# Loading expert 1's gate/up weights block by block in the first expert pair: SP transfers and the PE waits on them

A Trainium2 kernel in raw Bass, reviewed for correctness before it was run.

## The reference

~~~python
import jax, jax.numpy as jnp
from jax import lax
import numpy as np
D_MODEL = 1024
BATCH = 1
SEQ = 256
DEPTH = 1
DEC_BATCH = 8
DEC_SEQ = 1
PAST_LEN = 2048
PAGE_SIZE = 128
GLA_HEADS = 4
GLA_KEY_WIDTH = D_MODEL // 2
GLA_VAL_WIDTH = D_MODEL
GLA_DK = GLA_KEY_WIDTH // GLA_HEADS
GLA_DV = GLA_VAL_WIDTH // GLA_HEADS
GLA_GATE_RANK = 16
GLA_GATE_TAU = 16.0
GLA_CHUNK = 64
RG_WIDTH = D_MODEL
RG_BLOCKS = 8
RG_BLOCK_W = RG_WIDTH // RG_BLOCKS
CONV_W = 4
RG_C = 8.0
N_BRANCH = 2
N_IN = 2 * GLA_KEY_WIDTH + 2 * GLA_VAL_WIDTH + GLA_GATE_RANK + RG_WIDTH + N_BRANCH * D_MODEL
N_EXPERTS = 32
TOP_K = 4
D_EXPERT = D_MODEL
SWIGLU_LIMIT = 7.0
SWIGLU_ALPHA = 1.702
MOE_BLOCK = 128
DEEPNORM_ALPHA = (2.0 * DEPTH) ** 0.25
DEEPNORM_BETA = (8.0 * DEPTH) ** -0.25
LN_EPS = 1e-5
kernel_name = 'gla_rglru_moe_deepnorm_step'
def _layernorm(x, g, b):
    xf = x.astype(jnp.float32)
    mu = jnp.mean(xf, axis=-1, keepdims=True)
    var = jnp.mean(jnp.square(xf - mu), axis=-1, keepdims=True)
    return ((xf - mu) * lax.rsqrt(var + LN_EPS) * g.astype(jnp.float32) + b.astype(jnp.float32)).astype(x.dtype)
def _gla(q, k, v, log_a, s0):
    n_b, s_len, n_h, _ = q.shape
    dv = v.shape[-1]
    c = min(GLA_CHUNK, s_len)
    n_chunks = -(-s_len // c)
    pad = n_chunks * c - s_len
    def to_chunks(t):
        t = jnp.pad(t, ((0, 0), (0, pad), (0, 0), (0, 0)))
        return t.reshape(n_b, n_chunks, c, n_h, t.shape[-1]).transpose(1, 0, 3, 2, 4)
    mask = jnp.tril(jnp.ones((c, c), dtype=bool))
    def step(state, chunk):
        qc, kc, vc, gc = chunk
        b = jnp.cumsum(gc, axis=2)
        b_last = b[:, :, -1:, :]
        q_e = qc * jnp.exp(b)
        k_e = kc * jnp.exp(-b)
        scores = jnp.where(mask, jnp.einsum('bhtd,bhsd->bhts', q_e, k_e), 0.0)
        o = jnp.einsum('bhts,bhsv->bhtv', scores, vc) + jnp.einsum('bhtd,bhdv->bhtv', q_e, state)
        state = jnp.exp(b_last)[:, :, 0, :, None] * state + jnp.einsum('bhsd,bhsv->bhdv', kc * jnp.exp(b_last - b), vc)
        return state, o
    s_final, o = lax.scan(step, s0, (to_chunks(q), to_chunks(k), to_chunks(v), to_chunks(log_a)))
    o = o.transpose(1, 0, 3, 2, 4).reshape(n_b, n_chunks * c, n_h, dv)[:, :s_len]
    return o, s_final
def _rglru_scan(a, bx, h0):
    def combine(l, r):
        a_l, b_l = l
        a_r, b_r = r
        return a_l * a_r, a_r * b_l + b_r
    a_cum, h = lax.associative_scan(combine, (a, bx), axis=1)
    h = h + a_cum * h0[:, None, :]
    return h, h[:, -1]
def _token_mixers(x, s_gla, h0, conv_buf, w_in, gla_w_a2, gla_b_a, gla_norm_g, rg_conv_w, rg_conv_b,
                  rg_w_a, rg_b_a, rg_w_x, rg_b_x, rg_lambda, b_merge, w_branch, w_o):
    f32 = jnp.float32
    n_b, s_len, _ = x.shape
    proj = jnp.einsum('bsd,dn->bsn', x, w_in)
    cuts = (GLA_KEY_WIDTH, 2 * GLA_KEY_WIDTH, 2 * GLA_KEY_WIDTH + GLA_VAL_WIDTH,
            2 * GLA_KEY_WIDTH + 2 * GLA_VAL_WIDTH, 2 * GLA_KEY_WIDTH + 2 * GLA_VAL_WIDTH + GLA_GATE_RANK,
            2 * GLA_KEY_WIDTH + 2 * GLA_VAL_WIDTH + GLA_GATE_RANK + RG_WIDTH)
    q, k, v, g_out, a_low, xr, merge = jnp.split(proj, cuts, axis=-1)
    q = q.astype(f32).reshape(n_b, s_len, GLA_HEADS, GLA_DK) * (GLA_DK ** -0.5)
    k = k.astype(f32).reshape(n_b, s_len, GLA_HEADS, GLA_DK)
    v = v.astype(f32).reshape(n_b, s_len, GLA_HEADS, GLA_DV)
    log_a = jax.nn.log_sigmoid((a_low @ gla_w_a2 + gla_b_a).astype(f32)) / GLA_GATE_TAU
    o, s_gla_new = _gla(q, k, v, log_a.reshape(n_b, s_len, GLA_HEADS, GLA_DK), s_gla.astype(f32))
    mu = jnp.mean(o, axis=-1, keepdims=True)
    var = jnp.mean(jnp.square(o - mu), axis=-1, keepdims=True)
    o = (o - mu) * lax.rsqrt(var + LN_EPS) * gla_norm_g.astype(f32).reshape(GLA_HEADS, GLA_DV)
    o = o.reshape(n_b, s_len, GLA_VAL_WIDTH) * jax.nn.silu(g_out.astype(f32))
    conv_in = jnp.concatenate([conv_buf.astype(xr.dtype), xr], axis=1)
    xc = rg_conv_b.astype(f32) + sum(conv_in[:, j:j + s_len].astype(f32) * rg_conv_w[j].astype(f32)
                                     for j in range(CONV_W))
    conv_new = conv_in[:, s_len:]
    xb = xc.reshape(n_b, s_len, RG_BLOCKS, RG_BLOCK_W)
    r = jax.nn.sigmoid(jnp.einsum('bsnc,ncd->bsnd', xb, rg_w_a.astype(f32)).reshape(n_b, s_len, RG_WIDTH) + rg_b_a)
    i = jax.nn.sigmoid(jnp.einsum('bsnc,ncd->bsnd', xb, rg_w_x.astype(f32)).reshape(n_b, s_len, RG_WIDTH) + rg_b_x)
    log_a_rg = -RG_C * r * jax.nn.softplus(-rg_lambda.astype(f32))
    a = jnp.exp(log_a_rg)
    bx = jnp.sqrt(-jnp.expm1(2.0 * log_a_rg)) * (i * xc)
    h, h_new = _rglru_scan(a, bx, h0.astype(f32))
    gate_gla, gate_rg = jnp.split(jax.nn.sigmoid((merge + b_merge).astype(f32)), N_BRANCH, axis=-1)
    merged = (gate_gla * jnp.einsum('bsv,vd->bsd', o.astype(x.dtype), w_branch[0])
              + gate_rg * jnp.einsum('bsv,vd->bsd', h.astype(x.dtype), w_branch[1]))
    out = jnp.einsum('bsd,de->bse', merged.astype(x.dtype), w_o)
    return out, s_gla_new, h_new, conv_new
def _moe(x2d, router_w, router_b, moe_w_gu, moe_b_gu, moe_w_down, moe_b_down):
    f32 = jnp.float32
    n_tok, d = x2d.shape
    m = n_tok * TOP_K
    logits = jnp.dot(x2d.astype(f32), router_w.astype(f32)) + router_b.astype(f32)
    top_val, top_idx = lax.top_k(logits, TOP_K)
    top_w = jax.nn.softmax(top_val, axis=-1)
    flat_e = top_idx.reshape(-1).astype(jnp.int32)
    flat_tok = jnp.repeat(jnp.arange(n_tok, dtype=jnp.int32), TOP_K)
    flat_w = top_w.reshape(-1)
    order = jnp.argsort(flat_e)
    e_sorted = flat_e[order]
    counts = jnp.bincount(flat_e, length=N_EXPERTS).astype(jnp.int32)
    padded = (counts + MOE_BLOCK - 1) // MOE_BLOCK * MOE_BLOCK
    start_sorted = jnp.cumsum(counts) - counts
    ends_pad = jnp.cumsum(padded)
    start_pad = ends_pad - padded
    dest = start_pad[e_sorted] + jnp.arange(m, dtype=jnp.int32) - start_sorted[e_sorted]
    n_blocks = -(-m // MOE_BLOCK) + N_EXPERTS
    n_rows = n_blocks * MOE_BLOCK
    row_tok = jnp.full((n_rows,), n_tok, jnp.int32).at[dest].set(flat_tok[order])
    row_w = jnp.zeros((n_rows,), f32).at[dest].set(flat_w[order])
    block_e = jnp.minimum(jnp.searchsorted(ends_pad, jnp.arange(n_blocks, dtype=jnp.int32) * MOE_BLOCK, side='right'),
                          N_EXPERTS - 1)
    x_pad = jnp.concatenate([x2d, jnp.zeros((1, d), x2d.dtype)], axis=0)
    def expert_block(args):
        e, tok = args
        xb = x_pad[tok]
        hgu = xb @ moe_w_gu[e] + moe_b_gu[e]
        gate, up = hgu[:, :D_EXPERT], hgu[:, D_EXPERT:]
        gate = jnp.minimum(gate, SWIGLU_LIMIT)
        up = jnp.clip(up, -SWIGLU_LIMIT, SWIGLU_LIMIT)
        act = (up + 1.0) * gate * jax.nn.sigmoid(SWIGLU_ALPHA * gate)
        return act @ moe_w_down[e] + moe_b_down[e]
    out = lax.map(expert_block, (block_e, row_tok.reshape(n_blocks, MOE_BLOCK)))
    y = jnp.zeros((n_tok + 1, d), f32).at[row_tok].add(row_w[:, None] * out.reshape(n_rows, d).astype(f32))
    return y[:n_tok].astype(x2d.dtype)
def _decoder_layer(x, s_gla, h0, conv_buf, ln1_g, ln1_b, w_in, gla_w_a2, gla_b_a, gla_norm_g, rg_conv_w,
                   rg_conv_b, rg_w_a, rg_b_a, rg_w_x, rg_b_x, rg_lambda, b_merge, w_branch, w_o, ln2_g, ln2_b,
                   router_w, router_b, moe_w_gu, moe_b_gu, moe_w_down, moe_b_down):
    mix, s_gla_new, h_new, conv_new = _token_mixers(
        x, s_gla, h0, conv_buf, w_in, gla_w_a2, gla_b_a, gla_norm_g, rg_conv_w, rg_conv_b,
        rg_w_a, rg_b_a, rg_w_x, rg_b_x, rg_lambda, b_merge, w_branch, w_o)
    x = _layernorm(DEEPNORM_ALPHA * x + mix, ln1_g, ln1_b)
    n_b, s_len, d = x.shape
    ffn = _moe(x.reshape(n_b * s_len, d), router_w, router_b, moe_w_gu, moe_b_gu, moe_w_down, moe_b_down)
    x = _layernorm(DEEPNORM_ALPHA * x + ffn.reshape(n_b, s_len, d), ln2_g, ln2_b)
    return x, s_gla_new, h_new, conv_new
def setup_inputs(seed: int = 0) -> dict:
    key = jax.random.key(seed)
    ks = jax.random.split(key, 32)
    f32 = jnp.float32
    L, D, E, F = DEPTH, D_MODEL, N_EXPERTS, D_EXPERT
    def nrm(k, shape, scale):
        return jax.random.normal(k, shape, f32) * scale
    u = jax.random.uniform(ks[17], (L, RG_WIDTH), f32, 0.9, 0.999)
    s = u ** (1.0 / RG_C)
    rg_lambda = jnp.log(s) - jnp.log1p(-s)
    return {
        'x_prompt': nrm(ks[0], (BATCH, SEQ, D), 1.0),
        'x_sample': nrm(ks[1], (DEC_BATCH, DEC_SEQ, D), 1.0),
        'state_gla': nrm(ks[2], (L, DEC_BATCH, GLA_HEADS, GLA_DK, GLA_DV), 0.1),
        'state_rglru': nrm(ks[3], (L, DEC_BATCH, RG_WIDTH), 0.5),
        'state_conv': nrm(ks[4], (L, DEC_BATCH, CONV_W - 1, RG_WIDTH), 1.0),
        'ln1_g': 1.0 + nrm(ks[5], (L, D), 0.02),
        'ln1_b': nrm(ks[6], (L, D), 0.02),
        'w_in': nrm(ks[7], (L, D, N_IN), D ** -0.5),
        'gla_w_a2': nrm(ks[8], (L, GLA_GATE_RANK, GLA_KEY_WIDTH), GLA_GATE_RANK ** -0.5),
        'gla_b_a': nrm(ks[9], (L, GLA_KEY_WIDTH), 0.1),
        'gla_norm_g': 1.0 + nrm(ks[10], (L, GLA_VAL_WIDTH), 0.02),
        'rg_conv_w': nrm(ks[11], (L, CONV_W, RG_WIDTH), CONV_W ** -0.5),
        'rg_conv_b': nrm(ks[12], (L, RG_WIDTH), 0.02),
        'rg_w_a': nrm(ks[13], (L, RG_BLOCKS, RG_BLOCK_W, RG_BLOCK_W), RG_BLOCK_W ** -0.5),
        'rg_b_a': nrm(ks[14], (L, RG_WIDTH), 0.02),
        'rg_w_x': nrm(ks[15], (L, RG_BLOCKS, RG_BLOCK_W, RG_BLOCK_W), RG_BLOCK_W ** -0.5),
        'rg_b_x': nrm(ks[16], (L, RG_WIDTH), 0.02),
        'rg_lambda': rg_lambda,
        'b_merge': nrm(ks[18], (L, N_BRANCH * D), 0.02),
        'w_branch': nrm(ks[19], (L, N_BRANCH, GLA_VAL_WIDTH, D), GLA_VAL_WIDTH ** -0.5),
        'w_o': nrm(ks[20], (L, D, D), D ** -0.5 * DEEPNORM_BETA),
        'ln2_g': 1.0 + nrm(ks[21], (L, D), 0.02),
        'ln2_b': nrm(ks[22], (L, D), 0.02),
        'router_w': nrm(ks[23], (L, D, E), D ** -0.5),
        'router_b': nrm(ks[24], (L, E), 0.01),
        'moe_w_gu': nrm(ks[25], (L, E, D, 2 * F), D ** -0.5),
        'moe_b_gu': nrm(ks[26], (L, E, 2 * F), 0.02),
        'moe_w_down': nrm(ks[27], (L, E, F, D), F ** -0.5 * DEEPNORM_BETA),
        'moe_b_down': nrm(ks[28], (L, E, D), 0.02),
    }
def reference(x_prompt, x_sample, state_gla, state_rglru, state_conv, ln1_g, ln1_b, w_in, gla_w_a2, gla_b_a,
              gla_norm_g, rg_conv_w, rg_conv_b, rg_w_a, rg_b_a, rg_w_x, rg_b_x, rg_lambda, b_merge, w_branch, w_o,
              ln2_g, ln2_b, router_w, router_b, moe_w_gu, moe_b_gu, moe_w_down, moe_b_down):
    n_prompt = x_prompt.shape[0]
    xp, xs = x_prompt, x_sample
    gla_p, rg_p, conv_p, gla_s, rg_s, conv_s = [], [], [], [], [], []
    for layer in range(DEPTH):
        params = (ln1_g[layer], ln1_b[layer], w_in[layer], gla_w_a2[layer], gla_b_a[layer], gla_norm_g[layer],
                  rg_conv_w[layer], rg_conv_b[layer], rg_w_a[layer], rg_b_a[layer], rg_w_x[layer], rg_b_x[layer],
                  rg_lambda[layer], b_merge[layer], w_branch[layer], w_o[layer], ln2_g[layer], ln2_b[layer],
                  router_w[layer], router_b[layer], moe_w_gu[layer], moe_b_gu[layer], moe_w_down[layer],
                  moe_b_down[layer])
        xp, g_new, h_new, c_new = _decoder_layer(
            xp, jnp.zeros((n_prompt, GLA_HEADS, GLA_DK, GLA_DV), jnp.float32),
            jnp.zeros((n_prompt, RG_WIDTH), jnp.float32),
            jnp.zeros((n_prompt, CONV_W - 1, RG_WIDTH), x_prompt.dtype), *params)
        gla_p.append(g_new)
        rg_p.append(h_new)
        conv_p.append(c_new)
        xs, g_new, h_new, c_new = _decoder_layer(
            xs, state_gla[layer], state_rglru[layer], state_conv[layer], *params)
        gla_s.append(g_new)
        rg_s.append(h_new)
        conv_s.append(c_new)
    return (xp, xs, jnp.stack(gla_p), jnp.stack(rg_p), jnp.stack(conv_p),
            jnp.stack(gla_s), jnp.stack(rg_s), jnp.stack(conv_s))
_drawn_inputs = setup_inputs
def setup_inputs(seed=0):
    import zlib
    import numpy as np
    out = dict(_drawn_inputs(seed))
    spreads = {}
    factors = {'gla_norm_g': 5.151,
     'rg_b_a': 8.0,
     'rg_b_x': 7.833,
     'b_merge': 8.0,
     'ln2_g': 7.534,
     'ln2_b': 7.758,
     'moe_b_gu': 8.0,
     'moe_b_down': 6.101,
     'router_b': 3.344}
    for name, (base, spread) in spreads.items():
        noise = np.random.default_rng([zlib.crc32(name.encode()), seed]).standard_normal(out[name].shape)
        drawn = base * np.exp(spread * noise) if base else spread * noise
        out[name] = __import__('jax').numpy.asarray(drawn.astype(out[name].dtype))
    for name, factor in factors.items():
        out[name] = (out[name] * factor).astype(out[name].dtype)
    return out
~~~

## The kernel before

This version passed the check below.

Parts that the change does not touch are left out, as marked.

~~~python
import itertools
from contextlib import ExitStack
import concourse.bass as bass
from concourse import mybir
F32 = mybir.dt.float32
BF16 = mybir.dt.bfloat16
F32R = mybir.dt.float32r
I32 = mybir.dt.int32
ALU = mybir.AluOpType
ACT = mybir.ActivationFunctionType
AX_X = mybir.AxisListType.X
P = 128
D = 1024
NB = D // P
SEQ, DEC = 256, 8
T = SEQ + DEC
H, DK, DV = 4, 128, 256
CH = 64
NCH = SEQ // CH
RANK = 16
CW = 4
CIN = CW - 1 + SEQ + DEC * CW
COUT = CIN - (CW - 1)
E = 32
SPLITS = 3
CAP = 64
PAIRS = E // 2
PASSES = -(-T // CAP)
MIDDLE = 5
F = D
ALPHA = 2.0 ** 0.25
EPS = 1e-5
LIMIT, SWISH = 7.0, 1.702
TILES = [(0, P), (P, P), (2 * P, DEC)]
NT = len(TILES)
FAR = 4096.0
WCOL = 256
SLOT = NB * T
PACK = {}
# ... lines 40 to 45 left out
NPACK = _at
Y_BLOCKS = (range(4), range(4, 6), range(6, NB))
OUT_CONVP, OUT_CONVS, OUT_HP, OUT_HS = 0, 24, 24 + 192, 24 + 192 + 8
NOUT = OUT_HS + NB * DEC
# ... lines 50 to 64 left out
def build(nc, xT, w_in, w_branch, w_o, gla_w_a2, rg_w_a, rg_w_x, state_gla, pack, b_gu, ln2_g, ln2_b,
          router_b, w_gu, w_down, b_down, y_prompt, y_sample, gla_prompt, gla_sample, small):
    jobs = mixer_jobs()
    job = {n: i for i, n in enumerate(jobs)}
# ... lines 69 to 88 left out
    NSPLIT = len(split_jobs)
    NX = NSPLIT - 3 * NB
    split_of = {n: p for p, n in enumerate(split_jobs)}
    M0 = split_of["m0"]
    with ExitStack() as ctx:
        def sb(name, shape, dt=F32):
            return ctx.enter_context(nc.sbuf_tensor(name, shape, dt))
        def ps(name, shape):
            return ctx.enter_context(nc.psum_tensor(name, shape, F32))
        def sem(name):
            return ctx.enter_context(nc.semaphore(name))
        gu_at = -(-nc.sbuf_base // 32) * 32
        gu_w = sb("gu_w", [P, NB, 2 * F])
        dn_w = sb("dn_w", [P, NB, D])
        ring = dn_w[:, :, :].rearrange("p (s a) n -> p s (a n)", a=2).rearrange("p s (k n) -> p s k n", n=WCOL)
        gate_w = gu_w[:, 7, :].rearrange("p (w n d) -> p w n d", w=2, n=NB)
        dstate = [gu_w[:, 5 + i // 2, (i % 2) * D:(i % 2 + 1) * D] for i in range(4)]
        x_in = sb("x_in", [P, NB, T])
        WB = NB * P
# ... lines 108 to 123 left out
        HALF = H * T
# ... lines 125 to 135 left out
        vT = blocks(slot(9), NB)
        spare = gu_w[:, 5:7, :].rearrange("p a n -> p (a n)")
        za = blocks(slot(1, 224, HALF), H)
        bc = za
# ... lines 140 to 154 left out
        rw_b = slot(9, 1800, NB * E).rearrange("p (k e) -> p k e", k=NB)
        ln2 = gu_w[:, 0, :].rearrange("p (a n) -> p a n", a=2)
        dn_odd = [blocks(slot(5, 0, 4 * D), 4), blocks(slot(3, 0, 2 * D), 2), blocks(slot(0, 0, 2 * D), 2)]
        odd_blocks = [(0, i) for i in range(4)] + [(1, 0), (1, 1), (2, 0), (2, 1)]
        yacc = blocks(slot(4), NB)
        xg = blocks(slot(2, 0, NB * 2 * CAP), NB)
        HF = F // 2
# ... lines 162 to 171 left out
        b3 = slot(1, 1024, F).bitcast(BF16)[0:3 * E, :]
        braw = gu_w[0:3 * E, 4, :]
        y2 = slot(0, 0, NT * D).rearrange("p (t n) -> p t n", t=NT)
        consts = sb("consts", [P, NPACK])
# ... lines 176 to 219 left out
        QD = D // 4
# ... lines 221 to 231 left out
        NRX = (PASSES + 1) * E
# ... lines 233 to 242 left out
        GATE, UP, DOWN, ACTT = (pool4[:, i, :] for i in range(4))
        GATH, SCAT, SCAT2 = ub, ob, ub
        GATE1, UP1 = ob[:, 0, :], ob[:, 1, :]
        MID = [ob[:, 0, :], ob[:, 1, :], ub[:, 0, :], ub[:, 1, :]]
        FIN = [[ub[:, 0, :], ub[:, 1, :]], [ob[:, 0, :], ob[:, 1, :]]]
        FIND, SUMD = DOWN[:, 0:QD], GATE[:, 0:2]
        DOWN_EVEN, DOWN_LAST = GATE, [UP[:, 0:QD], ACTT[:, 0:QD]]
# ... lines 250 to 280 left out
        small_done = sem("small_done")
        gu_in = [sem(f"gu_in{k}") for k in range(NB // 2)]
        dn_even_in = [sem(f"dn_even_in{q}") for q in range(NB // 4)]
        dn_odd_in = [sem(f"dn_odd_in{i}") for i in range(3)]
        dn_one_in, gu_one_in = sem("dn_one_in"), sem("gu_one_in")
        dn_cols_in = [[sem(f"dn_cols_in{s}{i}") for i in range(2)] for s in range(2)]
        cols_done = sem("cols_done")
        gu_used, dn_used = sem("gu_used"), sem("dn_used")
        braw_in, b3_step, oh_ready = sem("braw_in"), sem("b3_step"), sem("oh_ready")
        eo_last = [sem(f"eo_last{i}") for i in range(2)]
# ... lines 291 to 323 left out
                self.eng, self.s, self.n, self.base = eng, s, 0, 0
            def done(self, ins):
                ins.then_inc(self.s, 1)
                self.n += 1
            def settle(self):
                self.eng.wait_ge(self.s, self.base + self.n)
        def moe_loops(eng, body, amid=None, last=PAIRS - 1):
            with eng.Fori(1, MIDDLE if amid else PAIRS // 2) as pair:
                body(pair, pair)
            if amid:
                amid()
                with eng.Fori(MIDDLE, PAIRS // 2) as pair:
                    body(pair, pair)
            eng.wait_ge(flag_done, 1)
            over = eng.value_load(flag[0:1, 0:1], min_val=0, max_val=1)
            with eng.If(over == 1):
                with eng.Fori(0, PASSES - 1) as turn:
                    with eng.Fori(PAIRS // 2, PAIRS - 1) as pair:
                        body(turn * PAIRS + pair, pair)
                    body(turn * PAIRS + (PAIRS - 1), PAIRS - 1)
                    with eng.Fori(0, PAIRS // 2) as pair:
                        body(turn * PAIRS + PAIRS + pair, pair)
            rest = over * ((PASSES - 1) * PAIRS)
            with eng.Fori(PAIRS // 2, last) as pair:
                body(rest + pair, pair)
            return rest + last
        block = ctx.enter_context(nc.Block())
        @block.sync
        def _(sp):
            def load_gu(k, e):
                rows = w_gu[0, e, k // 2 * 2 * P:(k // 2 + 1) * 2 * P, :].rearrange("(p a) n -> p a n", a=2)
                sp.dma_start(gu_w[:, k, :], rows[:, k % 2, :]).then_inc(gu_in[k // 2], 16)
            def load_two(k, e):
                sp.dma_start(gu_w[:, 2 * k:2 * k + 2, :], w_gu[0, bass.ds(e, 1), 2 * k * P:(2 * k + 2) * P, :]
                             .rearrange("e (p a) n -> (e p) a n", a=2)).then_inc(gu_in[k], 16)
            def down_rows(e, q):
                return w_down[0, bass.ds(e, 1), 4 * q * P:(4 * q + 4) * P, :].rearrange("e (p a) n -> (e p) a n", a=4)
            def load_even(q, e):
                sp.dma_start(dn_w[:, 4 * q:4 * q + 4, :], down_rows(e, q)).then_inc(dn_even_in[q], 16)
            def load_first(i):
                own = slice(i % 2 * 2, i % 2 * 2 + 2)
                sp.dma_start(dn_w[:, 2 * i:2 * i + 2, :], down_rows(0, i // 2)[:, own, :]).then_inc(dn_even_in[i // 2], 16)
            def load_odd(i, e):
                rows = (down_rows(e, 0), down_rows(e, 1)[:, 0:2, :], down_rows(e, 1)[:, 2:4, :])[i]
                sp.dma_start(dn_odd[i], rows).then_inc(dn_odd_in[i], 16)
            def load_one(half):
                own = slice(2 * half, 2 * half + 2)
                sp.dma_start(dn_odd[0][:, own, :], down_rows(1, 0)[:, own, :]
                             ).then_inc((dn_odd_in[0], dn_one_in)[half], 16)
            def load_x(half):
                own = slice(4 * half, 4 * half + 4)
                sp.dma_start(x_raw[:, own, :], xT[:, own, :]).then_inc(x_landed[half], 16)
            load_x(0)
            for i, (name, b, matrix, col) in enumerate(tiles):
                if i >= 4:
                    sp.wait_ge(w_lo, 2 * (i - 4) + 2)
                for b_, then in ((0, tile0_in), (1, tile_in[0])) if i == 0 else ():
                    own = slice(b_ * P, (b_ + 1) * P)
                    sp.dma_start(ring[:, 0, :, own], matrix[:, col:col + WCOL].rearrange("(k p) n -> p k n", p=P)[:, :, own]
                                 ).then_inc(then, 16)
                    if b_ == 0:
                        load_x(1)
                if i:
                    sp.dma_start(ring[:, i % 4, :, :],
                                 matrix[:, col:col + WCOL].rearrange("(k p) n -> p k n", p=P)).then_inc(tile_in[i % 4], 16)
                if i == 2:
                    sp.wait_ge(pads_set, 2)
                    sp.dma_start(low_w[:, :, 0:RANK], w_in[0, :, low0:low0 + RANK].rearrange("(k p) n -> p k n", p=P)
                                 ).then_inc(low_in, 16)
                    for j in range(4):
                        sp.dma_start(a2[32 * j:32 * j + RANK, :], gla_w_a2[0]).then_inc(a2_in, 16)
                    sp.dma_start(consts[:, :], pack).then_inc(pack_in, 16)
                if name == "wo" and b == 0:
                    wait_drained(sp, f"ot{NB - 1}")
                    sp.dma_start(x_res, xT).then_inc(x_again, 16)
                    wait_drained(sp, f"b1{NB - 1}")
                    load_one(0)
                if i == len(tiles) - 5:
                    wait_filled(sp, f"i{NB - 1}")
                    load_gu(7, 0)
                    sp.wait_ge(b3_step, 3)
                    load_gu(4, 0)
                    sp.wait_ge(od_full, DEC)
                    for b in range(4):
                        sp.wait_ge(dst_out[b], 32)
                    load_gu(5, 0)
                    load_gu(6, 0)
                if i == 5:
                    sp.dma_start(gate_w[:, 0, :, :], rg_w_a[0].rearrange("n c d -> c n d")).then_inc(gate_in, 16)
                    sp.dma_start(gate_w[:, 1, :, :], rg_w_x[0].rearrange("n c d -> c n d")).then_inc(gate_in, 16)
                    for part in range(3):
                        sp.dma_start(braw[part * E:(part + 1) * E, :], b_gu[0]).then_inc(braw_in, 16)
            for i in range(len(tiles) - 4, len(tiles)):
                sp.wait_ge(w_lo, 2 * i + 2)
                load_first(i % 4)
                if i == len(tiles) - 4:
                    wait_drained(sp, f"b0{NB - 1}")
                    load_odd(1, 1)
                    wait_filled(sp, f"b0{NB - 1}")
                    load_gu(3, 0)
            for p in range(SPLITS):
                wait_filled(sp, f"wo{NB - SPLITS + p}")
                load_gu((split_of[f"wo{NB - SPLITS + p}"]) % SPLITS, 0)
            wait_drained(sp, f"wo{NB - 1}")
            load_one(1)
            sp.wait_ge(lgt_full, 1)
            load_odd(2, 1)
            def next_gu(n, e):
                for k in range(NB // 2):
                    sp.wait_ge(gu_used, n * NB + 2 * k + 2 - NB)
                    load_two(k, e)
            def next_dn(n, e, odd):
                for i, used in enumerate((4, 6, 8) if odd else (4, 8)):
                    sp.wait_ge(dn_used, n * NB + used - 2 * NB)
                    (load_odd if odd else load_even)(i, e)
            def body(it, pair):
                for j in range(2):
                    e = j if pair is PAIRS - 1 else pair * 2 + 2 + j
                    next_gu(it * 2 + 2 + j, e)
                    next_dn(it * 2 + 2 + j, e, j)
            for k in range(2):
                rows = w_gu[0, 1, 0:2 * P, :].rearrange("(p a) n -> p a n", a=2)
                sp.wait_ge(gu_used, k + 1)
                sp.dma_start(gu_w[:, k, :], rows[:, k, :]).then_inc((gu_in[0], gu_one_in)[k], 16)
            for k in range(1, NB // 2):
                sp.wait_ge(gu_used, 2 * k + 2)
                load_two(k, 1)
            next_gu(2, 2)
            next_dn(2, 2, 0)
            next_dn(3, 3, 1)
            next_gu(3, 3)
            n = moe_loops(sp, body, last=PAIRS - 2) * 2 + 2
            for j in range(2):
                next_gu(n + j, E - 2 + j)
            next_dn(n, E - 2, 0)
            sp.wait_ge(dn_used, n * NB + 4 - NB)
            load_odd(0, E - 1)
            sp.wait_ge(dn_used, n * NB)
            for s in range(2):
                for i in range(2):
                    cols = slice(s * HF, (s + 1) * HF)
                    sp.dma_start(dn_odd[1 + i][:, :, cols], down_rows(E - 1, 1)[:, 2 * i:2 * i + 2, cols]
                                 ).then_inc(dn_cols_in[s][i], 16)
            sp.wait_ge(gu_used, (n + 1) * NB + 1)
            for i, row in enumerate((ln2_g, ln2_b)):
                sp.dma_start(ln2[:, i, :], row.partition_broadcast(P).rearrange("p a e -> p (a e)")).then_inc(ln2_in, 16)
            sp.wait_ge(y2_done, 1)
            sp.dma_start(y_prompt[0, 0:P, :], y2[:, 0, :]).then_inc(stored, 16)
            for s in range(2):
                cols = slice(s * HF, (s + 1) * HF)
                sp.wait_ge(y2_done, s + 2)
                sp.dma_start(y_prompt[0, P:SEQ, cols], y2[:, 1, cols]).then_inc(stored, 16)
            sp.wait_ge(stored, 16 * 7)
        @block.gpsimd
        def _(pool):
            g = nc.gpsimd
            g.memset(ident[:, :], 0.0).then_inc(pool_c, 1)
            g.memset(keep[:, :], 1.0).then_inc(pool_c, 1)
            g.iota(iota[:, :], pattern=[[1, CAP]], base=0, channel_multiplier=0,
                   allow_small_or_imprecise_dtypes=True).then_inc(pool_c, 1)
            pool.wait_ge(pool_c, 4)
            g.affine_select(out=ident[:, :], in_=ident[:, :], compare_op=ALU.not_equal, fill=1.0, base=0,
                            pattern=[[-1, P]], channel_multiplier=1).then_inc(pool_c, 1)
            g.affine_select(out=before[:, :], in_=ones[:, :], compare_op=ALU.is_gt, fill=0.0, base=0,
                            pattern=[[1, P]], channel_multiplier=-1).then_inc(pool_c, 1)
            for c in range(2):
                pool.wait_ge(pool_c, 6 + c)
                g.affine_select(out=causal[c * CH:(c + 1) * CH, :], in_=ones[c * CH:(c + 1) * CH, 0:CH],
                                compare_op=ALU.is_ge, fill=0.0, base=0, pattern=[[1, CH]],
                                channel_multiplier=-1).then_inc(pool_c, 1)
            pool.wait_ge(pool_c, 8)
            g.memset(keep[:, 0:SEQ:CH], 0.0).then_inc(pool_c, 1)
            g.memset(keep[:, SEQ:T], 0.0).then_inc(pool_c, 1)
            for part in range(3):
                pool.wait_ge(pool_c, 10 + part)
                g.iota(which[part * E:(part + 1) * E, :], pattern=[[0, CAP]], base=0, channel_multiplier=1,
                       allow_small_or_imprecise_dtypes=True).then_inc(pool_c, 1)
            pool.wait_ge(pool_c, 13)
            g.iota(eid[:, 0:E], pattern=[[1, E]], base=0, channel_multiplier=0,
                   allow_small_or_imprecise_dtypes=True).then_inc(pool_c, 1)
            pool.wait_ge(pool_c, 14)
            g.memset(eid[:, E:E + 1], 0.0).then_inc(pool_c, 1)
            pool.dma_start(rb[:, :], router_b.partition_broadcast(P).rearrange("p a e -> p (a e)")).then_inc(rb_in, 16)
            for name in ("kt0", "kt1", "kd", "sc"):
                wait_filled(pool, name)
            pool.wait_ge(gla_in, 5)
            for b in range(4):
                pool.dma_start(dstate[b].rearrange("p (h v) -> p h v", h=H),
                               state_gla[0, b].rearrange("h p v -> p h v")).then_inc(dst_in[b], 16)
            pool.wait_ge(pool_c, 15)
            def state_load(b):
                i = b % 4
                pool.wait_ge(dst_out[i], 16)
                pool.dma_start(dstate[i].rearrange("p (h v) -> p h v", h=H),
                               state_gla[0, b].rearrange("h p v -> p h v")).then_inc(dst_in[i], 16)
            for b in range(4):
                pool.wait_ge(d_done, b + 1)
                pool.wait_ge(od_full, b + 1)
                pool.dma_start(gla_sample[0, b].rearrange("h p v -> p h v"),
                               dstate[b].rearrange("p (h v) -> p h v", h=H)).then_inc(dst_out[b], 16)
                if b:
                    state_load(b + 3)
            state_load(7)
            for b in range(4, DEC):
                pool.wait_ge(d_done, b + 1)
                pool.wait_ge(od_full, b + 1)
                pool.dma_start(gla_sample[0, b].rearrange("h p v -> p h v"),
                               dstate[b % 4].rearrange("p (h v) -> p h v", h=H)).then_inc(dst_out[b % 4], 16)
            pool.wait_ge(s_done, NCH * H)
            pool.dma_start(gla_prompt[0, 0].rearrange("h p v -> p h v"), Sg[:, :, :]).then_inc(stored_early, 16)
            pool.wait_ge(small_done, 4)
            pool.dma_start(small, outs[:, :]).then_inc(stored_early, 16)
            pool.wait_ge(b_done, 2)
            pool.dma_start(bdn, b_down[0]).then_inc(bdn_in, 16)
            wait_drained(pool, f"wo{NB - 1}")
            pool.wait_ge(cdw_done, 3)
            g.tensor_copy(yacc, affine[:, NB:2 * NB].unsqueeze(2).to_broadcast([P, NB, T])).then_inc(yacc_set, 1)
            pool.wait_ge(stored_early, 32)
            for i in range(4):
                pool.wait_ge(dst_out[i], 32)
            for j in range(4):
                for i, row in enumerate((ln2_g, ln2_b)):
                    pool.dma_start(ln2d[32 * j:32 * j + DEC, i, :],
                                   row[:, j * QD:(j + 1) * QD].partition_broadcast(DEC).rearrange("p a e -> p (a e)")
                                   ).then_inc(ln2d_in, 16)
        @block.tensor
        def _(pe):
            mm = nc.tensor.matmul
            def project(name, stage=0):
                p = split_of[name]
                pe.wait_ge(w_hi, p + 1)
                if p >= SPLITS:
                    pe.wait_ge(w_lo, p + 1)
                open_job(pe, name)
                h, l = wh[p % SPLITS], wl[p % SPLITS]
                if p < SPLITS:
                    for k in range(NB):
                        if p == 0:
                            pe.wait_ge(x_lo, k + 1)
                        for i in range(2):
                            mm(bank(name)[:, 0:T], h[:, k, :], operands[0][i][k], start=(k == 0 and i == 0), stop=False)
                    pe.wait_ge(w_lo, p + 1)
                    for k in range(NB):
                        last = mm(bank(name)[:, 0:T], l[:, k, :], xh[:, k, :], start=False, stop=(k == NB - 1))
                    last.then_inc(fl(name), 1)
                    return
                for k in range(NB):
# ... lines 571 to 741 left out
                              stop=(k >= 4), skip_group_check=True)
                return last
            def turn_y(s):
                own = Y_BLOCKS[s]
                for t, (first, rows) in enumerate(TILES):
                    name = f"yt{t}{s}"
                    turn(name, [(bank(name)[0:rows, c * P:(c + 1) * P], yT[:, n, first:first + rows])
                                for c, n in enumerate(own)])
            def keep_clock(count):
                for i in range(count):
                    mm(ub[:, 1, 0:T], ident[:, :], consts[:, 0:T], start=True, stop=True)
            for n in range(6):
                project(f"wo{n}", 3)
            logits(range(4))
            turn_y(0)
            project("wo6", 3)
            turn_y(1)
            project("wo7", 3)
            logits(range(4, 7))
            wait_drained(pe, "wo7")
            turn_y(2)
            logits(range(7, NB)).then_inc(lgt_full, 1)
            pe.wait_ge(lgt_read, 1)
            open_job(pe, "lg")
            for t, (first, rows) in enumerate(TILES):
                last = mm(bank("lg")[0:rows, t * E:(t + 1) * E], lgs[:, first:first + rows], stack[:, :],
                          start=True, stop=True)
            last.then_inc(fl("lg"), 1)
            keep_clock(6)
            pe.wait_ge(sel_done, 2)
            open_job(pe, "rk")
            for t in range(NT):
                for s in range(t + 1):
                    mm(bank("rk")[:, t * E:(t + 1) * E], (before16 if s == t else ones16)[:, :], sel16[:, s, :],
                       start=(s == 0), stop=(s == t))
            for s in range(NT):
                last = mm(bank("rk")[:, NT * E:(NT + 1) * E], ones16[:, :], sel16[:, s, :], start=(s == 0), stop=(s == NT - 1))
            last.then_inc(fl("rk"), 1)
            keep_clock(1)
            pe.wait_ge(y_norm, NT)
            def gather_tile(half, t, start):
                rows = slice(0, P) if t < 2 else slice(32 * half, 32 * half + DEC)
                for c in range(4):
                    n = 4 * half + c
                    yield mm(GATH[:, half, c * P:(c + 1) * P], ytok[rows, t, n // 2 * 2 * P + n % 2:(n // 2 + 1) * 2 * P:2],
                             pick[rows, t, :], start=(start and c == 0), stop=False, skip_group_check=True)
            def gather_decode(start):
                for last in itertools.chain(*zip(gather_tile(0, 2, start[0]), gather_tile(1, 2, start[1]))):
                    pass
                return last
            def gather(half, then):
                for t in range(2):
                    for last in gather_tile(half, t, False):
                        pass
                last.then_inc(then, 1)
            def turn_weights(done, out=SCAT[:, 0, :]):
                for t, (first, rows) in enumerate(TILES):
                    last = nc.tensor.transpose(out[:, first:first + rows], wpick[0:rows, t, :],
                                               ident[0:rows, 0:rows])
                last.then_inc(done, 1)
            for t in range(2):
                pe.wait_ge(pick0, t + 1)
                for last in gather_tile(0, t, t == 0):
                    pass
            pe.wait_ge(picked, 1)
            gather_decode((False, True)).then_inc(gath0, 1)
            for name in ("yt12", "yt22", "lg", "rk"):
                wait_drained(pe, name)
            def final_rows(out, s, first, rows):
                for c in range(4):
                    mm(out[:, c * P:(c + 1) * P], yacc[:, 4 * s + c, first:first + rows], ident[:, :],
                       start=(c == 0), stop=False, is_transpose=True)
            def quarters(gate, up):
                return [((gate, up)[f // 2][f % 2 * CAP:(f % 2 + 1) * CAP, :], slice(f * HF, (f + 1) * HF))
                        for f in range(4)]
            def turn_act(n):
                pe.wait_ge(act_ready, n + 1)
                for c in range(4):
                    last = nc.tensor.transpose(ACTT[:, c * P:(c + 1) * P],
                                               act_s[:, c * P:(c + 1) * P], ident[:, :])
                last.then_inc(act_tr, 1)
            def down(n, it, odd, out=DOWN, act_rows=act_t, own=range(NB), first=False):
                pe.wait_ge(actt_ready, n + 1)
                if out is DOWN:
                    pe.wait_ge(eo_ready, n + 1)
                for k in own:
                    place, row = odd_blocks[k]
                    if odd:
                        pe.wait_ge(dn_odd_in[place], it * 16 + 16)
                        if first and k == 2:
                            pe.wait_ge(dn_one_in, 16)
                    else:
                        pe.wait_ge(dn_even_in[k // 4], it * 16 + 32)
                    block = dn_odd[place][:, row, :] if odd else dn_w[:, k, :]
                    for s in range(2):
                        last = mm(out[s * CAP:(s + 1) * CAP, :], act_rows[:, k % 4, k // 4 * CAP:(k // 4 + 1) * CAP],
                                  block[:, s * HF:(s + 1) * HF], start=(k == 0), stop=(k == NB - 1))
                    last.then_inc(dn_used, 1)
            def expert_bias(n):
                pe.wait_ge(gu_read, n + 1)
                pe.wait_ge(oh_ready, n + 1)
                for out, cols in quarters(GATE, UP):
                    mm(out, oh[:, :], b3[:, cols], start=True, stop=False)
            def first_pair():
                expert_bias(0)
                for k in range(NB):
                    if k == 4:
                        gather(1, gath0)
                    pe.wait_ge((xg0_act, xg0_dve)[k // 4], k % 4 + 1)
                    pe.wait_ge(gu_in[k // 2], 32)
                    for out, cols in quarters(GATE, UP):
                        last = mm(out, xg[:, k, 0:CAP], gu_w[:, k, cols], start=False, stop=(k == NB - 1))
                    last.then_inc(gu_used, 1)
                for k in range(NB):
                    if k == 4:
                        pe.wait_ge(oh_ready, 2)
                        for out, cols in quarters(GATE1, UP1):
                            mm(out, oh[:, :], b3[:, cols], start=False, stop=False)
                        turn_act(0)
                    pe.wait_ge(gu_in[k // 2], 48)
                    if k == 1:
                        pe.wait_ge(gu_one_in, 16)
                    for out, cols in quarters(GATE1, UP1):
                        last = mm(out, xg[:, k, CAP:2 * CAP], gu_w[:, k, cols], start=(k == 0), stop=(k == NB - 1))
                    last.then_inc(gu_used, 1)
                down(0, 0, 0)
                turn_act(1)
                pe.wait_ge(picked, 2)
                pe.wait_ge(scat_read, 1)
                gather_decode((True, True))
                for half in range(2):
                    gather(half, gath_done)
                pe.wait_ge(wpicked, 1)
                pe.wait_ge(gclip, 2)
                pe.wait_ge(gu_read, 3)
                turn_weights(scat_done)
                down(1, 0, 1, first=True)
            def amid():
                banks = iter(range(2 * NB + 1))
                def mid_bank():
                    m = next(banks)
                    if m >= 4:
                        pe.wait_ge(mid_read, m - 3)
                    return MID[m % 4]
                pe.wait_ge(scat_read, MIDDLE * 5 - 3)
                out = mid_bank()
                for t, (first, rows) in enumerate(TILES):
                    last = nc.tensor.transpose(out[0:E, first:first + rows], wtx[0:rows, t, 0:E], ident[0:rows, 0:rows])
                last.then_inc(mid_full, 1)
                pe.wait_ge(xg_ready, MIDDLE)
                for n in range(NB):
                    out = mid_bank()
                    for t, (first, rows) in enumerate(TILES):
                        own = slice(0, P) if t < 2 else slice(n // 4 * 32, n // 4 * 32 + DEC)
                        last = nc.tensor.transpose(out[:, first:first + rows], ytok[own, t, n * P:(n + 1) * P],
                                                   ident[own, own])
                    last.then_inc(mid_full, 1)
                pe.wait_ge(bdn_in, 16)
                pe.wait_ge(mid_read, 1)
                for n in range(NB):
                    mm(mid_bank()[:, 0:T], bdn[:, n * P:(n + 1) * P], wT, start=True, stop=True).then_inc(mid_full, 1)
                pe.wait_ge(mid_read, 2 * NB + 1)
            def up_products(n, j, blocks_):
                for k in blocks_:
                    pe.wait_ge(gu_in[k // 2], n * 16 + 32)
                    for out, cols in quarters(GATE, UP):
                        last = mm(out, xg[:, k, j * CAP:(j + 1) * CAP], gu_w[:, k, cols],
                                  start=False, stop=(k == NB - 1))
                    last.then_inc(gu_used, 1)
            def add_former(it):
                pe.wait_ge(eo_ready, it * 2 + 1)
                for d in range(4):
                    if d == 2:
                        expert_bias(it * 2 + 1)
                        turn_act(it * 2)
                    pe.wait_ge(scat_read, it * 5 - 3 + max(d - 1, 0))
                    for x in range(2):
                        last = mm((SCAT, SCAT2)[d % 2][:, x, 0:T], eo[:, (2 * d + x) * P:(2 * d + x + 1) * P],
                                  swT, start=True, stop=True)
                    last.then_inc(scat_done, 1)
            def body(it, pair):
                n = it * 2
                pe.wait_ge(xg_ready, it)
                expert_bias(n)
                up_products(n, 0, range(NB))
                add_former(it)
                down(n, it, 0)
                up_products(n + 1, 1, range(NB))
                pe.wait_ge(picked, it + 2)
                pe.wait_ge(scat_read, it * 5 + 1)
                gather_decode((True, True))
                gather(0, gath_done)
                turn_act(n + 1)
                gather(1, gath_done)
                pe.wait_ge(wpicked, it + 1)
                turn_weights(scat_done)
                down(n + 1, it, 1)
            def last_pair(it):
                n = it * 2
                pe.wait_ge(xg_ready, it)
                expert_bias(n)
                up_products(n, 0, range(NB))
                pe.wait_ge(scat_read, it * 5 - 3)
                for t in range(2):
                    for s in range(2):
                        final_rows(FIN[t][s], s, t * P, P)
                pe.wait_ge(eo_ready, it * 2 + 1)
                for c in range(NB):
                    row, col = c // 2 * 32, c % 2 * P
                    mm(FIND[row:row + DEC, col:col + P], yacc[:, c, SEQ:T], ident[:, :],
                       start=(c % 2 == 0), stop=False, skip_group_check=True)
                expert_bias(n + 1)
                turn_act(n)
                for t in range(2):
                    for s in range(2):
                        sum_rows(t, s, False)
                for q in range(4):
                    sum_decode(q, False)
                up_products(n + 1, 1, range(4))
                pe.wait_ge(wpicked, it + 1)
                pe.wait_ge(actt_ready, n + 1)
                turn_weights(scat_last, ACTT)
                up_products(n + 1, 1, range(4, NB))
                pe.wait_ge(gclip, n + 2)
                down(n, it, 0, out=DOWN_EVEN, own=range(4))
                pe.wait_ge(swt_last, 1)
                turn_act(n + 1)
                down(n, it, 0, out=DOWN_EVEN, own=range(4, NB))
                pe.wait_ge(gu_read, n + 3)
                pe.wait_ge(actt_ready, n + 2)
                pe.wait_ge(dn_odd_in[0], it * 16 + 16)
                for k in range(4):
                    for s in range(2):
                        last_cols(k, s)
                for i in range(2):
                    pe.wait_ge(dn_cols_in[0][i], 16)
                    for k in (4 + 2 * i, 5 + 2 * i):
                        last = last_cols(k, 0)
                last.then_inc(cols_done, 1)
                pe.wait_ge(dn_cols_in[1][0], 16)
                for k in (4, 5):
                    last_cols(k, 1)
# ... lines 984 to 1260 left out
        def _(v):
            me = Steps(v, dve)
            V = nc.vector
# ... lines 1264 to 1671 left out
            def clip(n, gate, up):
                v.wait_ge(gu_used, n * NB + NB)
                ts(gbuf, gate, LIMIT, None, ALU.min).then_inc(gclip, 1)
                ts(ubuf, up, LIMIT, -LIMIT, ALU.min, ALU.max).then_inc(gu_read, 1)
# ... lines 1676 to 1720 left out
            STEP = 2
# ... lines 1722 to 1786 left out
_NAMES = ("xT", "w_in", "w_branch", "w_o", "gla_w_a2", "rg_w_a", "rg_w_x", "state_gla", "pack", "moe_b_gu",
          "ln2_g", "ln2_b", "router_b", "moe_w_gu", "moe_w_down", "moe_b_down")
_OUTS = (("y_prompt", (1, SEQ, D)), ("y_sample", (DEC, 1, D)), ("gla_prompt", (1, 1, H, DK, DV)),
         ("gla_sample", (1, DEC, H, DK, DV)), ("small", (P, NOUT)))
def kernel(**inputs):
# ... lines 1792 to 1816 left out
    for name in _NAMES:
        a = np.ascontiguousarray(x[name])
        arrays[f"in_{name}"] = a
        args.append(nc.dram_tensor(f"in_{name}", a.shape, mybir.dt.from_np(a.dtype), kind="ExternalInput").ap())
    for name, shape in _OUTS:
        args.append(nc.dram_tensor(f"out_{name}", shape, F32, kind="ExternalOutput").ap())
# ... lines 1823 to 1835 left out
~~~

## The change

The change refills the gate/up weight buffer for expert 1 one 1 MiB block at a time. Each block is requested as soon as expert 0's products with that block are finished, so SP no longer waits for two blocks to come free before issuing a double load. Even blocks report on the pair's own `gu_in` semaphore and odd blocks on `gu_one_in`. PE then waits for a rising count on `gu_one_in` before each odd block, so expert 1's products can start earlier and follow the loads closely.

~~~diff
--- before.py
+++ after.py
@@ -440,15 +440,12 @@
                 for j in range(2):
                     e = j if pair is PAIRS - 1 else pair * 2 + 2 + j
                     next_gu(it * 2 + 2 + j, e)
                     next_dn(it * 2 + 2 + j, e, j)
-            for k in range(2):
-                rows = w_gu[0, 1, 0:2 * P, :].rearrange("(p a) n -> p a n", a=2)
+            for k in range(NB):
+                rows = w_gu[0, 1, k // 2 * 2 * P:(k // 2 + 1) * 2 * P, :].rearrange("(p a) n -> p a n", a=2)
                 sp.wait_ge(gu_used, k + 1)
-                sp.dma_start(gu_w[:, k, :], rows[:, k, :]).then_inc((gu_in[0], gu_one_in)[k], 16)
-            for k in range(1, NB // 2):
-                sp.wait_ge(gu_used, 2 * k + 2)
-                load_two(k, 1)
+                sp.dma_start(gu_w[:, k, :], rows[:, k % 2, :]).then_inc((gu_in[k // 2], gu_one_in)[k % 2], 16)
             next_gu(2, 2)
             next_dn(2, 2, 0)
             next_dn(3, 3, 1)
             next_gu(3, 3)
@@ -858,10 +855,10 @@
                         for out, cols in quarters(GATE1, UP1):
                             mm(out, oh[:, :], b3[:, cols], start=False, stop=False)
                         turn_act(0)
                     pe.wait_ge(gu_in[k // 2], 48)
-                    if k == 1:
-                        pe.wait_ge(gu_one_in, 16)
+                    if k % 2:
+                        pe.wait_ge(gu_one_in, 16 * (k // 2 + 1))
                     for out, cols in quarters(GATE1, UP1):
                         last = mm(out, xg[:, k, CAP:2 * CAP], gu_w[:, k, cols], start=(k == 0), stop=(k == NB - 1))
                     last.then_inc(gu_used, 1)
                 down(0, 0, 0)
~~~

## The check

The check is the build for the chip, then a run in the instruction-level simulator with its race detector on. The run must end, and the outputs must be finite and agree with the reference within bounds. The ways it can end:

A. it passes
B. a data race: two accesses to the same memory (SBUF, PSUM or DRAM) that nothing orders, a PSUM bank conflict among them
C. a semaphore race: a wait that different increments can meet, or an increment or clear that is not ordered with a wait and can change what the wait sees
D. deadlock or hang: instructions wait on each other for ever, whether the build finds the cycle, the simulator stops, or the run times out
E. NaN or inf turns up in an output or on the way
F. wrong values: finite, but they differ from the reference by more than the check allows
G. a read of memory that was never written or still holds another tile's data, or an access out of bounds
H. the build refuses the kernel: no space, an operand or instruction that the hardware rules do not allow, or a check of the builder such as low-precision accumulation
I. the chip stops the program with an error

## The review, before the run

**Slices and shapes.** For block k, `rows` is the 256-row group `k // 2`, split as `(p a) n -> p a n`, and `rows[:, k % 2, :]` gives [128, 2048]. This is the row layout that `load_gu` and `load_two` use, so `gu_w[:, k, :]` receives the right rows. Safe.

**Reuse of `gu_w` (expert 0 read, expert 1 write).** SP holds `sp.wait_ge(gu_used, k + 1)` before it overwrites block k. PE increments `gu_used` on the last matmul of each block, in order. Safe.

**Reuse of `gu_w` (expert 1 read, expert 2 write).** `next_gu(2, 2)` waits for `gu_used` at 10, 12, 14 and 16, so PE has finished both blocks of each pair. Safe, provided PE's own waits covered the loads.

**Counts on `gu_in`.** Expert 0 adds 2 × 16 = 32 to each of the four semaphores. Expert 1 now adds 16 from the even block, which makes 48 and matches `pe.wait_ge(gu_in[k // 2], 48)`. Expert 2's `load_two` makes 64, which is `n * 16 + 32` at n = 2. Later trips are unchanged.

**Early increments on `gu_in`.** Expert 1's even block may now raise `gu_in[1]` while PE is at expert 0's k = 3 wait for 32. PE had already seen 32 at k = 2 before that load could issue. The old code did the same on `gu_in[0]`. Safe.

**Counts on `gu_one_in`.** Four transfers add 16 each, for k = 1, 3, 5, 7. PE waits for 16, 32, 48 and 64. The totals agree, so no wait starves, and SP needs only expert 0's progress. No deadlock.

**Which increments meet each wait on `gu_one_in`.** This is the doubtful place. The loads are released by `gu_used` at 2, 4, 6 and 8, all of which come from expert 0's loop. That loop waits on `gu_in` at 32 and on `xg0_act`/`xg0_dve`, and never on `gu_one_in`. SP does not wait on `gu_one_in` either. Nothing therefore requires load 1 to finish before load 3 is issued, and all four can be in flight together.

A DMA's 16 is the sum of separate +1 writes by its engines. The Trainium skill (DMA: Bandwidth & Descriptors) says completion is not FIFO per issuing engine, and that two in-flight DMAs sharing a semaphore can meet a wait before the first has landed. With numbers: load 1 may have 12 engines done and load 3 may have 4. The count is 16, `pe.wait_ge(gu_one_in, 16)` passes, and PE reads block 1 while a quarter of its engines are still writing.

The waits for 32 and 48 have the same weakness. Only the wait for 64 is unambiguous, because it needs every increment. The adjacent wait on `gu_in[k // 2]` covers only the even block and does not close the gap.

The former code gave `gu_one_in` exactly one transfer and one wait at its full value. Other loads waited for separately have their own semaphores: `tile0_in` beside `tile_in[0]`, `dn_one_in` beside `dn_odd_in[0]`, and the four `dn_cols_in`. Where visible loads share a semaphore, the wait is for the full sum or the earlier load has been waited for first. The new loop is the exception.

**How it would show.** In the simulator's timing the loads may well land in order, giving right values. The race detector asks what is ordered, and would object to a wait that increments from different unordered DMAs can meet. The unordered access to `gu_w` blocks 1, 3 and 5 is the same fault seen as a data race, but the semaphore should be reported first.

**Numerics, PSUM, uninitialised reads.** The matmul order, start/stop flags, banks and operands are untouched. No new allocation is made.

**Least trusted:** `pe.wait_ge(gu_one_in, 16 * (k // 2 + 1))` together with four concurrent increments on that one semaphore. A semaphore per odd block would close it.

Chances: A 0.11, B 0.07, C 0.78, D 0.01, E 0.005, F 0.01, G 0.005, H 0.005, I 0.005.
Forecast: C.

## The result

The version failed with a semaphore race.

~~~text
SemaphoreRace: PE (I-3432) waits for semaphore $197 gu_one_in >= 16, which can be met by SP (I-185) (incremented it to 16) and also by SP (I-193) (incremented it to 48): on hardware the wait may pass after either.
~~~

## The repair

A later version passed the same check. Against the failing version:

~~~diff
--- before.py
+++ after.py
@@ -276,19 +276,19 @@
         y_stat, y_var, y_std, y_rs, y_norm = (sem(n) for n in ("y_stat", "y_var", "y_std", "y_rs", "y_norm"))
         pick0 = sem("pick0")
         cdw_done, gath0, xg0_act, xg0_dve = (sem(n) for n in ("cdw_done", "gath0", "xg0_act", "xg0_dve"))
         mid_full, mid_read, yacc_set = sem("mid_full"), sem("mid_read"), sem("yacc_set")
         lg_done, ex_done, sel_done, flag_done = (sem(n) for n in ("lg_done", "ex_done", "sel_done", "flag_done"))
         small_done = sem("small_done")
         gu_in = [sem(f"gu_in{k}") for k in range(NB // 2)]
         dn_even_in = [sem(f"dn_even_in{q}") for q in range(NB // 4)]
         dn_odd_in = [sem(f"dn_odd_in{i}") for i in range(3)]
-        dn_one_in, gu_one_in = sem("dn_one_in"), sem("gu_one_in")
+        dn_one_in, gu_one_in = sem("dn_one_in"), [sem(f"gu_one_in{k}") for k in range(NB // 2)]
         dn_cols_in = [[sem(f"dn_cols_in{s}{i}") for i in range(2)] for s in range(2)]
         cols_done = sem("cols_done")
         gu_used, dn_used = sem("gu_used"), sem("dn_used")
         braw_in, b3_step, oh_ready = sem("braw_in"), sem("b3_step"), sem("oh_ready")
         eo_last = [sem(f"eo_last{i}") for i in range(2)]
         dec_rows, dec_sums, dec_var, dec_std, dec_done, ln2d_in = (
             sem(n) for n in ("dec_rows", "dec_sums", "dec_var", "dec_std", "dec_done", "ln2d_in"))
         lgt_full, lgt_read = sem("lgt_full"), sem("lgt_read")
         swt_last, last_full, scat_last = (sem(n) for n in ("swt_last", "last_full", "scat_last"))
@@ -438,19 +438,19 @@
                     (load_odd if odd else load_even)(i, e)
             def body(it, pair):
                 for j in range(2):
                     e = j if pair is PAIRS - 1 else pair * 2 + 2 + j
                     next_gu(it * 2 + 2 + j, e)
                     next_dn(it * 2 + 2 + j, e, j)
             for k in range(NB):
                 rows = w_gu[0, 1, k // 2 * 2 * P:(k // 2 + 1) * 2 * P, :].rearrange("(p a) n -> p a n", a=2)
                 sp.wait_ge(gu_used, k + 1)
-                sp.dma_start(gu_w[:, k, :], rows[:, k % 2, :]).then_inc((gu_in[k // 2], gu_one_in)[k % 2], 16)
+                sp.dma_start(gu_w[:, k, :], rows[:, k % 2, :]).then_inc((gu_in[k // 2], gu_one_in[k // 2])[k % 2], 16)
             next_gu(2, 2)
             next_dn(2, 2, 0)
             next_dn(3, 3, 1)
             next_gu(3, 3)
             n = moe_loops(sp, body, last=PAIRS - 2) * 2 + 2
             for j in range(2):
                 next_gu(n + j, E - 2 + j)
             next_dn(n, E - 2, 0)
             sp.wait_ge(dn_used, n * NB + 4 - NB)
@@ -851,19 +851,19 @@
                     last.then_inc(gu_used, 1)
                 for k in range(NB):
                     if k == 4:
                         pe.wait_ge(oh_ready, 2)
                         for out, cols in quarters(GATE1, UP1):
                             mm(out, oh[:, :], b3[:, cols], start=False, stop=False)
                         turn_act(0)
                     pe.wait_ge(gu_in[k // 2], 48)
                     if k % 2:
-                        pe.wait_ge(gu_one_in, 16 * (k // 2 + 1))
+                        pe.wait_ge(gu_one_in[k // 2], 16)
                     for out, cols in quarters(GATE1, UP1):
                         last = mm(out, xg[:, k, CAP:2 * CAP], gu_w[:, k, cols], start=(k == 0), stop=(k == NB - 1))
                     last.then_inc(gu_used, 1)
                 down(0, 0, 0)
                 turn_act(1)
                 pe.wait_ge(picked, 2)
                 pe.wait_ge(scat_read, 1)
                 gather_decode((True, True))
                 for half in range(2):
~~~

## Why

The fault lies in one semaphore shared by four loads that can all be in flight together. SP's new loop runs `for k in range(NB)` and ends each trip with `.then_inc((gu_in[k // 2], gu_one_in)[k % 2], 16)`. The odd trips k = 1, 3, 5 and 7 therefore all add 16 to `gu_one_in`. PE tries to tell them apart by a running count: `pe.wait_ge(gu_one_in, 16 * (k // 2 + 1))`, which is 16, 32, 48 and 64.

A running count below the full sum shows that a given load has landed only if no later load can add to the count first. SP holds each one back with `sp.wait_ge(gu_used, k + 1)`, so the four are released at `gu_used` values 2, 4, 6 and 8. All of those come from expert 0's eight blocks in `first_pair`.

PE reaches its wait for 16 at block 1 of expert 1, after it has issued the products that raise `gu_used` to 9. By then all four odd loads may have been issued. Neither SP nor expert 0's products wait on `gu_one_in`, so nothing makes load 1 finish before loads 3, 5 and 7 are issued. Increments from any of them can help bring the semaphore to 16.

The tool states this. The wait `gu_one_in >= 16` "can be met by SP (I-185) (incremented it to 16) and also by SP (I-193) (incremented it to 48)". A wait and a DMA per trip make two instructions. I-185 and I-193 then lie four trips apart, which fits k = 1 and k = 5, the first and third loads on this semaphore.

The preceding `pe.wait_ge(gu_in[k // 2], 48)` does not help, because of expert 1's two blocks in the pair it counts only the even one. In the version before, `gu_one_in` had one load and one wait for its full 16. The other expert 1 loads went to separate `gu_in[k]` semaphores.

The repair turns `gu_one_in` into four semaphores, has SP increment `gu_one_in[k // 2]`, and has PE run `pe.wait_ge(gu_one_in[k // 2], 16)`. Each semaphore now receives one transfer of 16 and meets one wait for 16, so that wait can only mean that its own block has landed.

This is a cure and not a way round the checker: the wait now gates the block that the next matmuls read. All three hunks are needed, and none of the changed lines is unrelated. The block-by-block loading and the use of `gu_in` for even blocks stay as they were, and that version passed, so they were not the fault.

The evidence leaves some points open. The message names the increments to 16 and 48 and not the one to 32. The waits for 32 and 48 are weak by the same reasoning, but no message names them. No run shows whether the failing version's values would have been wrong in the simulator's timing, nor whether a data race on `gu_w` would have been reported next.

## On a chip

Yes, it could do harm: PE could pass the wait for block 1 on increments from later loads and multiply expert 1's tokens by rows of `gu_w` that still hold expert 0's weights, giving finite wrong values. This rests on the Trainium skill's page "DMA: Bandwidth & Descriptors", which says that completion is not FIFO per issuing engine and reports stale partitions on trn2 when two DMAs in flight shared one semaphore. No chip run of this kernel is shown.

## The review in hindsight

The review was right in both letter and place. The deciding step was to ask what releases each odd load: "The loads are released by `gu_used` at 2, 4, 6 and 8, all of which come from expert 0's loop." Together with the remark that neither that loop nor SP waits on `gu_one_in`, this shows that all four can be in flight at PE's first wait. Matching totals (four times 16 against a last wait of 64) were not taken as proof that the intermediate waits were sound.

It also cleared the early increment on `gu_in[1]`, on the ground that PE had already seen 32 before that load could issue. The repaired version keeps those lines and passed.

Its worked example pairs loads 1 and 3, while the tool named the increments to 16 and 48. The argument covers both pairs, so this is no real flaw.

## What to carry to other kernels

When a change makes several DMAs share one semaphore with rising waits, check each intermediate wait and not only the total. For each one, ask what forces the earlier transfer to be complete before the later transfer is issued; issue order on one engine does not do this. If nothing does, give each transfer its own semaphore, or wait for the sum of all the transfers that can be in flight on it before any of the data is read.
